# A change to a kernel

A Trainium2 kernel in raw Bass. Each change is traced through the code before it is run; then its result is given, and at the end why.

## The inputs

From the reference program:

~~~python
D_MODEL = 1024
BATCH = 1
SEQ = 256
DEPTH = 2
CTX_LEN = 256
GRID_W = 64
EPS = 1e-6
A_HEADS = 4
A_QK = 128
A_V = 256
A_WIDTH = A_HEADS * A_V
A_CHUNK = 64
F_BIAS_LO = 3.0
F_BIAS_HI = 6.0
B_HEADS = 8
B_QK = 64
B_V = 128
B_WIDTH = B_HEADS * B_V
B_QBLOCK = 128
ROPE_AXIS_DIM = B_QK // 2
ROPE_THETA = 10000.0
C_GROUPS = 4
C_GROUP_DIM = 256
C_WIDTH = C_GROUPS * C_GROUP_DIM
N_BRANCH = 3
COL_SIZES = (
    A_HEADS * A_QK, A_HEADS * A_QK, A_WIDTH, 4 * A_HEADS, A_WIDTH, A_WIDTH,
    B_HEADS * 2 * B_QK, B_HEADS * 2 * B_QK, B_WIDTH, B_WIDTH,
    C_WIDTH, C_WIDTH,
    N_BRANCH * D_MODEL,
)
D_IN = 2 * A_HEADS * A_QK + 3 * A_WIDTH + 4 * A_HEADS + 4 * B_HEADS * B_QK + 2 * B_WIDTH + 2 * C_WIDTH + N_BRANCH * D_MODEL
HEAD_DIM = 64
MEM_LEN = 256
Q_BLOCK = 128
NEG = -1e30
A_HEADS_2 = 8
A_KV_HEADS = 2
B_KV_HEADS = 2
B_WINDOW = 128
C_HEADS = 8
C_Q_RANK = 256
C_KV_RANK = 128
C_NOPE = 64
C_ROPE = 32
C_V = 64
D_HEADS = 8
D_WIN_R = 8
D_WIN_C = 16
X_HEADS = 4
def setup_inputs(seed=0):
    out = dict(first_inputs(seed))
    for name, value in second_inputs(seed + 1).items():
        if name != "x":
            out[name + "_2"] = value
    return out
def setup_inputs(seed=0):
    import zlib
    import numpy as np
    out = dict(_drawn_inputs(seed))
    spreads = {}
    factors = {'norm_w': 7.103,
     'a_norm_w': 8.0,
     'q_norm_w': 8.0,
     'k_norm_w': 8.0,
     'lambda_q1': 6.69,
     'lambda_k1': 5.162,
     'lambda_q2': 5.05,
     'lambda_k2': 6.487,
     'subln_w': 8.0,
     'g_mix_2': 3.146,
     'g_qa_2': 8.0,
     'g_ka_2': 8.0,
     'sink_b_2': 64.0,
     'g_cq_2': 8.0,
     'g_ckv_2': 8.0,
     'rpb_d_2': 4.803,
     'g_xq_2': 7.324,
     'g_mem_2': 4.435,
     'g_ffn_2': 3.16}
    for name, (base, spread) in spreads.items():
        noise = np.random.default_rng([zlib.crc32(name.encode()), seed]).standard_normal(out[name].shape)
        drawn = base * np.exp(spread * noise) if base else spread * noise
        out[name] = jnp.asarray(drawn.astype(out[name].dtype))
    for name, factor in factors.items():
        out[name] = (out[name] * factor).astype(out[name].dtype)
    return out
~~~

## The kernel

This version passes the check below. Parts that the changes do not touch are left out, as marked.

~~~python
import math
from contextlib import ExitStack
import numpy as np
import concourse.bass as bass
from concourse import mybir
F32 = mybir.dt.float32
F32R = mybir.dt.float32r
I32 = mybir.dt.int32
ALU = mybir.AluOpType
ACT = mybir.ActivationFunctionType
AX = mybir.AxisListType.X
EPS = 1e-6
# ... lines 13 to 20 left out
def plan_units():
# ... lines 22 to 82 left out
    def x_v():
        for j in range(2):
            add("x_v", [("w_xkv_2", 0, r(512 + 256 * j, 768 + 256 * j))])
    for l in range(2):
        if l == 0:
# ... lines 88 to 90 left out
            for base in (0, 768):
                for j in range(2):
                    add("ab_q", [("w_in_ab_2", 0, pairs(base, 2 * j) + pairs(base, 2 * j + 1))])
            x_v()
# ... lines 95 to 147 left out
    def wait_ge(self, signal, *events):
        if not self.real:
            return
        v = max(signal.at[event] for event in events)
        if self.seen.get(signal.name, 0) < v:
            self.seen[signal.name] = v
            self.x.wait_ge(signal.sem, v)
# ... lines 155 to 158 left out
def program(nc, wpk, xin, memt, vec, tabs, tabs2, rpb, out):
# ... lines 160 to 171 left out
    with ctx:
# ... lines 173 to 176 left out
        PS = ctx.enter_context(nc.psum_tensor("PS", [128, 8, 512], F32))
# ... lines 178 to 197 left out
        projected = signal("projected")
        pe_step = signal("pe_step")
        hi_split = signal("hi_split")
        act_step = signal("act_step")
        lo_split = signal("lo_split")
        dve_step = signal("dve_step")
# ... lines 204 to 410 left out
        def stage_of(l):
            return (("ab", "cd")[l], 0)
        def tensor_program(P):
# ... lines 414 to 419 left out
            def keep(n, b):
                for _ in range(n):
                    mm(bank(b)[:, 0:128], ident, ident)
# ... lines 423 to 537 left out
            def branch_a(l):
# ... lines 539 to 547 left out
                def first_units(lag):
                    ug, uq = place["gate", l], place["a_qk", 4 * l]
                    if l:
                        keep(11, 7)
# ... lines 552 to 574 left out
                if l:
                    keep(16, 7)
# ... lines 577 to 628 left out
            def outputs_turned(l, h):
                i0 = 2 * l
                if l and h == 3:
                    keep(9, 7)
# ... lines 633 to 684 left out
            def merge_b(l):
# ... lines 686 to 720 left out
                if l:
                    keep(7, 7)
# ... lines 723 to 769 left out
            def branch_b(l):
# ... lines 771 to 775 left out
                if l == 0:
                    keep(3, 5)
# ... lines 778 to 788 left out
                for n in range(B_BASE[l]):
                    p, kind, t_ = b_chunk(l, n)
                    i, half = divmod(t_, 2)
# ... lines 792 to 801 left out
                    if half == 0:
# ... lines 803 to 820 left out
                    proj_k(bank(b)[:, 256 * half:256 * half + 256], u, H, h_ready(l), 8, 128 * t_, ("b_" + kind, l, p, t_),
                           *([("unit", u)] if t_ == 3 else []))
            def branch_c(l):
# ... lines 824 to 826 left out
                P.wait_ge(pool_step, "half")
# ... lines 828 to 860 left out
                        if g:
                            P.wait_ge(dve_step if c else act_step, ("c_uc", l, g - 1, c))
                        else:
                            P.wait_ge(dve_step, ("m_value", l, "b", 6 + c))
                        for s in seqs:
                            for t_ in range(2):
                                t = mm(bank(2 + c)[:, 256 * s:256 * s + 256], c_u[:, 2 * s + t_, 128 * c:128 * c + 128], CS[:, t_, 512:768],
                                       t_ == 0, t_ == 1)
                        t.then_inc(*pe_step.mark(("c_f1", l, g, c)))
                return output
            def project_out(l):
                t0, N = lay(l)
                for j in range(4):
                    u = place["w_out", 4 * l + j]
                    for h in range(2):
                        P.wait_ge(dve_step, ("X", l, 2 * j + h - 2)) if j else P.wait_ge(act_step, ("m_gate", l, "c", 6 + h))
                        if l and j == 0 and h == 0:
                            keep(9, 0)
                        proj_t(bank(h)[:, 0:N], u, 128 * h, 128, H, lambda k: (dve_step, ("merged", l, k)), 0, 8, t0, N,
                               ("w_out", l, 2 * j + h), *([("unit", u)] if h else []))
                    if l == 0 and j == 0:
                        ada_turn(23)
                if l == 0:
                    keep(6, 7)
                    rstd_sums(1)
                    keep(6, 7)
                    rstd_spread(1)
            def norm_sums(name):
                P.wait_ge(act_step, ("square", name, 7))
                P.wait_ge(dve_step, ("squared", name, 6))
                if name == "gmix0":
                    P.wait_ge(dve_step, ("mem", 7))
                sums(6, [sqs[0], sqs[7]], 256, o1024[:, 0:1], 1, 0, (name, "sums"))
            def norm_spread(name):
                P.wait_ge(dve_step, (name, "root"))
                spread(6, inv, 256, 1, 0, (name, "spread"))
            def normed(name):
                return lambda k: (dve_step, (name, k))
            def mem(k):
                return dve_step, ("mem_low", k)
            def two(u, b, hl, ready, event):
                for c in range(2):
                    proj_t(bank(b)[:, 256 * c:256 * c + 256], u, 128 * c, 128, hl, ready, 0, 8, 0, 256, event, *([("unit", u)] if c else []))
            def twok(u, b, hl, ready, event):
                for i in range(2):
                    proj_k(bank(b)[:, 256 * i:256 * i + 256], u, hl, ready, 8, 128 * i, event, *([("unit", u)] if i else []))
            def resid(stage, tag, n_units, kn, cols, first_free):
                l = stage[1]
                for j in range(n_units):
                    u = place[tag, j + (n_units * l if tag == "x_o" else 0)]
                    for i in range(cols // 256):
                        b = i % 2 if cols > 256 else j % 2
                        x = (cols // 256) * j + i
                        P.wait_ge(*first_free(b)) if x < 2 else P.wait_ge(dve_step, (stage, "x", x - 2))
                        for c in range(2):
                            proj_t(bank(b)[:, 256 * c:256 * c + 256], u, 256 * i + 128 * c, 128, Y2, lambda k: (dve_step, (stage, "y", k)),
                                   0, kn, 0, 256, (stage, "x", x), *([("unit", u)] if c and i == cols // 256 - 1 else []))
            def heads(stage, n_heads, qf, kf, vf, ofun, first_s, first_t, ofree, need, between=None):
                def scores(s):
                    for h in (2 * s, 2 * s + 1):
                        need(h)
                        P.wait_ge(*freed(stage, h - 4)) if s >= 2 else first_s(h)
                    for qt in range(2):
                        for h in (2 * s, 2 * s + 1):
                            t = mm(v2(s_bank(stage, h))[:, qt], qf(h, qt), kf(h))
                            if qt:
                                t.then_inc(*pe_step.mark((stage, "s", h)))
                def denominators(p):
                    for h in (2 * p, 2 * p + 1):
                        P.wait_ge(dve_step, (stage, "rc", h))
                        ofree(h)
                    for qt in range(2):
                        for h in (2 * p, 2 * p + 1):
                            m = ofun(h).shape[0]
                            o = 0 if m == 128 else 64 * (h % 2)
                            t = mm(y_bank(stage, h)[o:o + m, 256 + 128 * qt:384 + 128 * qt], head_rc(h, qt).to_broadcast([128, m]), ident)
                            if qt:
                                t.then_inc(*pe_step.mark((stage, "den", h)))
                scores(0)
                for s in range(n_heads // 2 + 2):
                    if between:
                        between(s)
                    if s == 1:
                        keep({"ab": 8, "cd": 3, "x": 7}[stage[0]], 0 if stage[0] == "ab" else 4)
                    if s + 1 < n_heads // 2:
                        scores(s + 1)
                    if s >= 2:
                        denominators(s - 2)
                        if stage[0] == "x" and s == 2:
                            keep(6, 2)
                        for h in (2 * s - 4, 2 * s - 3):
                            P.wait_ge(act_step, (stage, "wt", h))
                        for kb in range(2):
                            for h in (2 * s - 4, 2 * s - 3):
                                t = mm(ofun(h), vf(h, kb), SMT[:, h % 2, kb], kb == 0, kb == 1)
                                if kb:
                                    t.then_inc(*pe_step.mark((stage, "pv", h)))
                    if 1 <= s <= n_heads // 2:
                        for h in (2 * s - 2, 2 * s - 1):
                            P.wait_ge(act_step, (stage, "exp", h))
                            P.wait_ge(act_step, (stage, "wt", h - 2)) if s >= 2 else first_t(h)
                            for kb in range(2):
                                for qt in range(2):
                                    t = turned(bank(4 + h % 2)[:, 256 * kb + 128 * qt:256 * kb + 128 * qt + 128],
                                               SM[h % 4][:, qt, 128 * kb:128 * kb + 128])
                            t.then_inc(*pe_step.mark((stage, "wt", h)))
            def memory(i, half, b):
                tag, j = ("x_k", "x_v")[i // 2], i % 2
                u = place[tag, j]
                if tag == "x_k":
                    proj_t(bank(b)[:, 256 * half:256 * half + 256], u, 128 * half, 128, M2, mem, 0, 8, 0, 256, (tag, 0, j),
                           *([("unit", u)] if half else []))
                else:
                    proj_k(bank(b)[:, 256 * half:256 * half + 256], u, M2, mem, 8, 128 * half, (tag, 0, j),
                           *([("unit", u)] if half else []))
            def rope(key, src, n, perm, m, b, after):
                P.wait_ge(*after)
                for i in range(n):
                    t = mm(bank(b)[0:m, 256 * i:256 * i + 256], perm[0:m, 0:m], src[0:m, i])
                t.then_inc(*pe_step.mark((key, "rot")))
            def self_attention():
                hm = normed("gmix0")
                P.wait_ge(consts_in, "second")
                u = place["ab_k", 0]
                P.wait_ge(act_step, ("x_k", 0, 0))
                two(u, 0, GA, hm, "ab_k")
                u = place["ab_v", 0]
                P.wait_ge(act_step, ("x_k", 0, 1))
                keep(5, 1)
                twok(u, 1, GA, hm, "ab_v")
                P.wait_ge(act_step, "ab_ksq")
                P.wait_ge(act_step, ("rs", "gmix0"))
                sums(6, [sqk], 256, b_ocol, 2, 0, "ab_k0_sums")
                for i in range(4):
                    kind, j = divmod(i, 2)
                    u = place["ab_q", i]
                    if i >= 2:
                        P.wait_ge(dve_step, ("ab_q", i - 2))
                    elif i == 0:
                        P.wait_ge(dve_step, "ab_k")
                    else:
                        P.wait_ge(act_step, "ab_v")
                    for c in range(2):
                        proj_t(bank(j)[:, 256 * c:256 * c + 256], u, 128 * c, 128, GA, hm, 0, 8, 0, 256, ("ab_q", i),
                               *([("unit", u)] if c else []))
                        if c == 0 and i == 0:
                            P.wait_ge(dve_step, "ab_k0_root")
                            spread(6, colS[:, 40:44], 256, 2, 0, "ab_k0_spread")
                        if c == 0 and i == 1:
                            rope("ab_k0", kraw[:, 0:1], 1, perm2, 128, 7, (dve_step, "ab_k0_norm"))
                            rope("ab_k1", kraw[:, 1:2], 1, perm2, 128, 5, (dve_step, "ab_k"))
                        if c == 0 and i == 2:
                            P.wait_ge(dve_step, ("ab_q_root", 0))
                            spread(6, colS[:, 40:48], 512, 2, 0, ("ab_q_spread", 0))
                        if c == 0 and i == 3:
                            P.wait_ge(act_step, ("ab_qsq", 1))
                            P.wait_ge(dve_step, ("ab_q_norm", 0))
                            sums(6, [tm(512, [512])], 512, b_ocol, 2, 0, ("ab_q_sums", 1))
                    if i == 1:
                        P.wait_ge(act_step, ("ab_qsq", 0))
                        sums(6, [tm(0, [512])], 512, b_ocol, 2, 0, ("ab_q_sums", 0))
                    if i == 2:
# ... lines 1023 to 1038 stand in the diff
                def kf(h):
                    return K[64 * (h % 2):64 * (h % 2) + 64, h // 8]
                def vf(h, kb):
                    o = 128 * (h // 8) + 64 * (h % 2)
                    return VV[:, kb, o:o + 64]
# ... lines 1044 to 1056 stand in the diff
                u = place["cq", 0]
                P.wait_ge(dve_step, ("dn", 0, 6))
                keep(5, 0)
                two(u, 0, GB, hm, "cq")
                norm_sums("gmix1")
                u = place["ckv", 0]
                P.wait_ge(dve_step, ("dn", 0, 7))
                proj_t(bank(1)[:, 0:256], u, 0, 128, GB, hm, 0, 8, 0, 256, "ckv")
                norm_spread("gmix1")
                P.wait_ge(dve_step, "cq_raw")
                w, v = weights(u)
                for k in range(8):
                    for n_, (a_, b_) in enumerate(((w, GB[0]), (w, GB[1]), (v, GB[0]))):
                        t = mm(bank(0)[0:32, 0:256], a_[:, k, 128:160], b_[:, k, 0:256], k == 0 and n_ == 0, k == 7 and n_ == 2)
                t.then_inc(*projected.mark("kr", ("unit", u)))
                P.wait_ge(act_step, "cq_sq")
                P.wait_ge(act_step, ("rs", "gmix1"))
                sums(6, [csq[:, 0], csq[:, 1]], 256, o256[:, 0:1], 1, 0, "cq_sums")
                for i in range(4):
                    kind, j = divmod(i, 2)
                    u = place[("d_q", "d_k")[kind], j]
                    if i >= 2:
                        P.wait_ge(dve_step, ("d_qk", i - 2))
                    else:
                        P.wait_ge(dve_step, ("kr", "ckv_raw")[j])
                    two(u, j, GB, hm, ("d_qk", i))
                    if i == 0:
                        P.wait_ge(dve_step, "cq_root")
                        spread(6, colS[:, 40:42], 256, 1, 0, "cq_spread")
                    if i == 1:
                        P.wait_ge(dve_step, "kr")
                        mm(bank(7)[64:96, 0:256], permc[64:96, 64:96], kr[64:96, 0]).then_inc(*pe_step.mark("kr_rot"))
                        P.wait_ge(dve_step, "cq_norm")
                        P.wait_ge(act_step, "ckv_sq")
                        sums(6, [ksq[:, 0]], 256, o128[:, 0:1], 1, 0, "ckv_sums")
                    if i == 2:
                        P.wait_ge(dve_step, "ckv_root")
                        spread(6, colS[:, 40:42], 256, 1, 0, "ckv_spread")
                for j in range(2):
                    u = place["d_v", j]
                    P.wait_ge(dve_step, ("d_qk", 2 + j))
                    twok(u, j, GB, hm, ("d_v", j))
                u = place["uq", 0]
                P.wait_ge(dve_step, "cq")
                for h in range(8):
                    b = h // 2 % 2
                    P.wait_ge(act_step, ("qc", h // 2 - 2) if h >= 4 else ("d_v", b))
                    proj_t(bank(b)[0:96, 256 * (h % 2):256 * (h % 2) + 256], u, 96 * h, 96, CQ, None, 0, 2, 0, 256, ("qc", h // 2),
                           *([("unit", u)] if h == 7 else []))
                    if h in (3, 5, 7):
                        i = h // 2 - 1
                        if i == 2:
                            P.wait_ge(dve_step, "qc0_rope")
                        rope(f"qc{i}", QC[:, 2 * i:2 * i + 2], 2, permc, 96, 6 + (i + 0) % 2, (act_step, ("qc", i)))
                u = place["ukv", 0]
                P.wait_ge(dve_step, "ckv")
                for h in range(8):
                    if h == 2:
                        P.wait_ge(dve_step, "qc1_rope")
                        rope("qc3", QC[:, 6:8], 2, permc, 96, 7, (act_step, ("qc", 3)))
                    b = h // 2 % 2
                    P.wait_ge(act_step, ("kc", h // 2 - 2) if h >= 4 else ("qc", 2 + b))
                    proj_t(bank(b)[0:64, 256 * (h % 2):256 * (h % 2) + 256], u, 128 * h, 64, CKV, None, 0, 1, 0, 256, ("kc", h // 2))
                w, v = weights(u)
                for i in range(2):
                    wv = lambda z: z[:, 0].rearrange("p (h c) -> p h c", c=128)[:, :, 64:128]
                    P.wait_ge(act_step, ("kc", 2 + i))
                    for n_, (a_, b_) in enumerate(((CKV[0], w), (CKV[0], v), (CKV[1], w))):
                        t = mm(bank(i), a_[:, 0, 128 * i:128 * i + 128], wv(b_), n_ == 0, n_ == 2)
                    t.then_inc(*projected.mark(("vc", i), *([("unit", u)] if i else [])))
                def qf(h, qt):
                    o = 64 * (h % 2)
                    return QC[0:96, h, 128 * qt:128 * qt + 128] if h < 8 else QD[o:o + 64, h % 8 // 2, 128 * qt:128 * qt + 128]
                def kf(h):
                    o = 64 * (h % 2)
                    return KC[0:96, h] if h < 8 else KD[o:o + 64, h % 8 // 2]
                def vf(h, kb):
                    return VC_[:, kb, h] if h < 8 else VD[:, kb, 64 * (h % 8):64 * (h % 8) + 64]
                def ofun(h):
                    return y_bank(("cd", 0), h)[64 * (h % 2):64 * (h % 2) + 64, 0:256]
                def ofree(h):
                    P.wait_ge(dve_step, (("cd", 0), "o", h // 2 - 2)) if h >= 4 else P.wait_ge(act_step, ("vc", 1))
                def need(h):
# ... lines 1140 to 1143 left out
                heads(("cd", 0), 16, qf, kf, vf, ofun, lambda h: None, lambda h: None, ofree, need)
                resid(("cd", 0), "cd_out", 4, 8, 256, lambda b: (dve_step, (("cd", 0), "o", 6 + b)))
            def freed(stage, h):
                masked = stage[0] in ("ab", "cd") and h >= 8
                return (dve_step, (stage, "masked", h)) if masked else (act_step, (stage, "exp", h))
            def second_block(l):
                if l == 0:
                    for i in range(2):
                        for half in range(2):
                            P.wait_ge(dve_step, ("X", 1, 6 + i))
                            memory(i, half, i)
# ... lines 1155 to 1167 left out
                def need(h):
# ... lines 1169 to 1173 left out
                def ofree(h):
                    if h >= 2:
                        P.wait_ge(dve_step, (("x", l), "o", h - 2))
                heads(("x", l), 4, lambda h, qt: Q[:, h, 128 * qt:128 * qt + 128], lambda h: x_keys(l, h),
                      lambda h, kb: x_values(l, h, kb), lambda h: bank(h % 2)[:, 0:256],
                      lambda h: None, lambda h: None, ofree, need)
                resid(("x", l), "x_o", 2, 4, 512, lambda b: (dve_step, (("x", l), "o", 2 + b)))
                for j in range(22):
# ... lines 1182 to 1186 left out
                    for c in range(2):
# ... lines 1188 to 1191 left out
                        if j == 0 and c == 0:
                            keep(7, gu_free)
# ... lines 1194 to 1210 left out
            keep(21, 7)
            head_keys(0)
            keep(4, 7)
# ... lines 1214 to 1218 left out
            for q in range(1, NADA):
                if q == 6:
                    keep(6, 2)
                    ada_turn(5)
                    keep(9, 2)
# ... lines 1224 to 1240 left out
            keep(6, 4)
            norm_sums("gfin")
            keep(6, 4)
            norm_spread("gfin")
        def scalar_program(A):
# ... lines 1246 to 1588 left out
                A.wait_ge(pe_step, (name, "spread"))
                act(rs2, bank(6)[:, 0:256], ACT.Copy, ("rs", name))
            def memory(i, b):
                tag, j = ("x_k", "x_v")[i // 2], i % 2
                A.wait_ge(projected, (tag, 0, j))
                act(xk[:, 2 * j:2 * j + 2] if tag == "x_k" else xv[:, :, 256 * j:256 * j + 256], v2(b), ACT.Copy, (tag, 0, j))
                if tag == "x_k":
                    used(tag, j)
            def head_tokens():
                A.wait_ge(mem_in, "head")
                for k in range(8):
                    if k == 4:
                        high(converted[0], 0)
                    act(MEM_HL[0][:, k], MEM[:, k], ACT.Copy, ("head_hi", k), scale=vcol("gmem1", k))
                high(converted[0], 1)
                convert(converted[1])
                for k in range(8):
                    if k >= 4:
                        A.wait_ge(dve_step, ("mem_squared", k - 3))
                    act(mem_sqs[k], MEM[:, k], ACT.Square, ("mem_square", k))
            def head_values(j):
                A.wait_ge(projected, ("mem_v", j))
                A.wait_ge(dve_step, "mem_root")
                A.wait_own(act_step)
                for i in range(2):
                    act(MEM[:, 4 + j + 2 * i], v2(j)[:, i], ACT.Copy, ("mem_v", j), scale=colS[:, 60 + i:61 + i])
            def heads(stage, n_heads, masked, scale, sink, between):
                def first(h):
                    P_, c = SM[h % 4], 8 * (h % 4)
                    nb, sm_ = colS[:, c + 2:c + 4], colS[:, c + 4:c + 6]
                    A.wait_ge(dve_step, (stage, "nb", h))
                    s = P_ if masked(h) else v2(s_bank(stage, h))
                    for qt in range(2):
                        act(P_[:, qt], s[:, qt], ACT.Exp, (stage, "exp", h), bias=nb[:, qt:qt + 1],
                            scale=1.0 if masked(h) else scale(h, qt), accum_out=sm_[:, qt:qt + 1])
                    if sink(h) is not None:
                        for qt in range(2):
                            act(colS[:, c + qt:c + qt + 1], vcol("sink", sink(h)), ACT.Exp, (stage, "sink", h), bias=nb[:, qt:qt + 1])
                def transposed(h):
                    A.wait_ge(pe_step, (stage, "wt", h))
                    if h >= 2:
                        A.wait_ge(pe_step, (stage, "pv", h - 2))
                    act(SMT[:, h % 2], v2(4 + h % 2), ACT.Copy, (stage, "wt", h))
                def denominators(i):
                    A.wait_ge(pe_step, (stage, "pv", last_head(stage, i)))
                    if i >= 2:
                        A.wait_ge(dve_step, (stage, "o", i - 2))
                    act(den_sb[:, i % 2], y_bank(stage, last_head(stage, i))[:, 256:512], ACT.Copy, (stage, "den", i))
                def high(i):
                    A.wait_ge(dve_step, (stage, "o", i))
                    act(Y2[0][:, i], y_sb[:, i % 2], ACT.Copy, (stage, "y", i))
                for s in range(n_heads // 2 + 2):
                    if s < n_heads // 2:
                        first(2 * s)
                        first(2 * s + 1)
                    if between:
                        between(s)
                    if s >= 2:
                        for i in outputs_of(stage, s - 2):
                            denominators(i)
                    if 1 <= s <= n_heads // 2:
                        transposed(2 * s - 2)
                        transposed(2 * s - 1)
                    if s >= 2:
                        for i in outputs_of(stage, s - 2):
                            high(i)
            def self_attention():
                A.wait_ge(projected, "ab_k")
                act(sqk, bank(0)[:, 0:256], ACT.Square, "ab_ksq")
                used("ab_k", 0)
                norm_copy("gmix0")
                A.wait_ge(projected, "ab_v")
                A.wait_ge(dve_step, ("gmix0", "root"))
                for i in range(2):
                    act(VV[:, i], v2(1)[:, i], ACT.Copy, "ab_v", scale=inv[:, i:i + 1])
                used("ab_v", 0)
                for i in range(4):
                    kind, j = divmod(i, 2)
                    A.wait_ge(projected, ("ab_q", i))
                    if kind == 0:
# ... lines 1669 to 1677 stand in the diff
                      lambda h: (h % 8) // 2 + 4 * (h % 2) if h >= 8 else None, between)
                resid_units("ab_out", 0, 4, ("ab", 0), "gxq0")
            def resid_units(tag, base, n, stage, name):
                for j in range(n):
                    if j < n - 1:
                        convert(unit_after(place[tag, base + j]))
                    for x in range(4 * j // n, 4 * (j + 1) // n):
                        A.wait_ge(dve_step, (stage, "x", x))
                        ahead(name, 2 * x)
                        ahead(name, 2 * x + 1)
                convert(unit_after(place[tag, base + n - 1]))
            def latent_attention():
                A.wait_ge(projected, "cq")
                act(csq, v2(0), ACT.Square, "cq_sq")
                used("cq", 0)
                A.wait_ge(projected, "ckv")
                act(ksq[:, 0], bank(1)[:, 0:256], ACT.Square, "ckv_sq")
                norm_copy("gmix1")
                used("ckv", 0)
                for i in range(4):
                    kind, j = divmod(i, 2)
                    A.wait_ge(projected, ("d_qk", i))
                    used(("d_q", "d_k")[kind], j)
                    if i == 1:
                        A.wait_ge(dve_step, "cq_norm")
                        act(CQ[0], cw, ACT.Copy, "cq_hi")
                    if i == 3:
                        A.wait_ge(dve_step, "ckv_norm")
                        act(CKV[0], kw, ACT.Copy, "ckv_hi")
                        exp_table()
                        A.wait_ge(dve_step, "kr_rope")
                        act(KC[64:96], kr[64:96].to_broadcast([32, 8, 256]), ACT.Copy, "kc")
                for j in range(2):
                    A.wait_ge(projected, ("d_v", j))
                    for i in range(2):
                        act(VD[:, i, 256 * j:256 * j + 256], v2(j)[:, i], ACT.Copy, ("d_v", j), scale=inv[:, i:i + 1])
                    used("d_v", j)
                for i in range(4):
                    A.wait_ge(projected, ("qc", i))
                    act(QC[0:96, 2 * i:2 * i + 2], v2(i % 2)[0:96], ACT.Copy, ("qc", i))
                for i in range(4):
                    A.wait_ge(projected, ("kc", i))
                    act(KC[0:64, 2 * i:2 * i + 2], v2(i % 2)[0:64], ACT.Copy, ("kc", i))
                for i in range(2):
                    A.wait_ge(projected, ("vc", i))
                    act(VC_[:, i].rearrange("p h c -> p (h c)"), bank(i), ACT.Copy, ("vc", i))
                def between(s):
                    if s < 4:
                        used_part(("uq", "ukv")[s // 2], 0, s % 2)
                heads(("cd", 0), 16, lambda h: h >= 8, lambda h, qt: 96.0 ** -0.5 if h < 8 else 0.125, lambda h: None, between)
                resid_units("cd_out", 0, 4, ("cd", 0), "gxq1")
            def second_block(l):
                if l == 0:
                    memory(0, 0)
                    memory(1, 1)
                    self_attention()
                else:
                    latent_attention()
                for j in range(2):
                    A.wait_ge(projected, ("xq", l, j))
                    act(Q[:, 2 * j:2 * j + 2], v2(j), ACT.Copy, ("xq", l, j))
                    used("x_q", 2 * l + j)
                heads(("x", l), 4, lambda h: False, lambda h, qt: invq[:, qt:qt + 1], lambda h: None, None)
                resid_units("x_o", 2 * l, 2, ("x", l), f"gffn{l}")
                def mid(j):
                    A.wait_ge(dve_step, ("gu", l, j))
                    act(MID[0][:, j], g_of(j)[:, 1], ACT.Copy, ("mid", l, j))
                def lows(j):
                    A.wait_ge(projected, ("gu", l, j))
                    if j >= 2:
                        A.wait_ge(dve_step, ("gu_sum", l, j - 2))
                    act(low_sums[j % 2], gu_banks(j)[:, :, 256:512], ACT.Copy, ("gu_low", l, j))
                for j in range(22):
                    lows(j)
                    used("gu", 22 * l + j)
                    if j == 1:
                        norm_copy(f"gffn{l}")
                    if j:
                        silu(l, j - 1)
                    if j >= 2:
# ... lines 1758 to 1816 left out
        def vector_program(D):
# ... lines 1818 to 2271 left out
            def heads(stage, n_heads, scale, mask, sink, between=None):
# ... lines 2273 to 2377 left out
            def self_attention():
# ... lines 2379 to 2387 left out
                for i in range(4):
# ... lines 2389 to 2394 left out
                    if i == 2:
                        D.wait_ge(pe_step, ("ab_q_sums", 0))
                        root(colS[:, 40:48], colS[:, 48:56], bank(6)[:, 0:8], ("ab_q_root", 0), more=eps8)
                        used("ab_q", 1)
# ... lines 2399 to 2407 left out
                    D.wait_ge(projected, ("ab_q", i))
                    if kind == 0:
                        D.wait_ge(act_step, ("ab_qsq", j))
                        ts(flat, bank(j), vcol("gqa"), None, ALU.mult, None, ("ab_q", i))
                    else:
                        tt(xw, v2(j), rs2x2, ALU.mult, ("ab_q", i))
                    if i != 1:
                        used("ab_q", i)
# ... lines 2416 to 2419 left out
                for j in range(2):
                    rope(f"ab_q{2 + j}", QB[:, 2 * j:2 * j + 2], tm(3584 + 512 * j, [2, 256]), 2, rope1d, 128, 5 - j)
                def between(s):
                    if 1 <= s <= 4:
                        used_part("x_v", (s - 1) // 2, (s - 1) % 2)
                heads(("ab", 0), 16, lambda h: 0.125, lambda h: winm if h >= 8 else None,
                      lambda h: (h % 8) // 2 + 4 * (h % 2) if h >= 8 else None, between)
                resid(("ab", 0), "ab_out", 0, 4, 256, "gxq0")
            def latent_attention():
# ... lines 2429 to 2483 left out
                heads(("cd", 0), 16, lambda h: 96.0 ** -0.5 if h < 8 else 0.125,
                      lambda h: BB[:, :, h % 8].rearrange("p q r k -> p q (r k)") if h >= 8 else None, lambda h: None, between)
                resid(("cd", 0), "cd_out", 0, 4, 256, "gxq1")
            def second_block(l):
# ... lines 2488 to 2507 left out
                heads(("x", l), 4, lambda h: None, lambda h: None, lambda h: None)
# ... lines 2509 to 2596 left out
        def pool_program(G):
# ... lines 2598 to 2616 left out
            def branch_b(l):
                G.wait_ge(rest_in, "all")
                if l == 0:
                    for t in range(2):
                        G.x.tensor_copy(CS[:, t, 512:641], CS[:, t, 0:129]).then_inc(*pool_step.mark())
                        G.x.tensor_copy(CS[:, t, 641:768], CS[:, t, 257:384]).then_inc(*pool_step.mark("half"))
# ... lines 2623 to 2675 left out
            def second_block(l):
                if l == 0:
# ... lines 2678 to 2685 left out
                    for j in range(2):
                        rope(f"ab_q{2 + j}", tm(3584 + 512 * j, [2, 256]), 2, rope1d, 128)
# ... lines 2688 to 2711 left out
        def sync_program(S):
# ... lines 2713 to 2743 left out
            for u in range(len(units)):
# ... lines 2745 to 2764 left out
                if u == place["ab_q", 0]:
# ... lines 2766 to 2810 left out
def tables():
# ... lines 2812 to 2843 left out
    def perm(half, dims, offs):
        P = np.zeros((128, 128))
        for o in offs:
            for k in range(dims // 2):
                P[o + k + half, o + k] = -1
                P[o + k, o + k + half] = 1
# ... lines 2850 to 2929 left out
~~~

## The check

Each version is built for the chip and then run in the instruction-level simulator with its race detector on. The run must end, and the outputs must be finite and agree with the reference within bounds. A version can fail by a data race, a semaphore race, a deadlock, NaN or inf, wrong values, a read of memory that it has not written, or a refusal by the build. The simulator fills memory that was never written with NaN and refuses most reads of bytes that still belong to an earlier tile. The race detector takes semaphore waits and drains, with what follows from them, as order. Queue order serves between TensorE's matmuls and transposes, except in the row-tile case below; on another engine it does not order a compute instruction's write after an earlier compute instruction's read, whatever the distance. It also counts as data races, when nothing orders them, two engines on one PSUM bank and 32-partition quadrant, reads included; two matmuls from different row tiles of one tiling mode into one bank and quadrant; and two Pool instructions in which different Q7 cores both read or both write the same 16 partitions, the cores being counted from each operand's start partition. A wait on an engine's compute instruction covers its earlier compute instructions. Most reads of SBUF or PSUM bytes last written under another tensor's name are refused, padding included.

## Change 1, to the kernel above

~~~diff
--- before.py
+++ after.py
@@ -1023,16 +1023,17 @@
                         rope("ab_q0", tm(2560, [2, 256]), 2, perm2, 128, 4, (dve_step, ("ab_q_norm", 0)))
                 P.wait_ge(dve_step, ("ab_q_root", 1))
                 spread(6, colS[:, 40:48], 512, 2, 0, ("ab_q_spread", 1))
+                P.wait_ge(dve_step, ("ab_q", 2))
                 for half in range(2):
-                    memory(2, half, 2)
+                    memory(2, half, 0)
                 P.wait_ge(dve_step, "ab_k0_rope")
                 rope("ab_q1", tm(3072, [2, 256]), 2, perm2, 128, 7, (dve_step, ("ab_q_norm", 1)))
                 P.wait_ge(dve_step, "ab_k1_rope")
                 rope("ab_q2", tm(3584, [2, 256]), 2, perm2, 128, 5, (dve_step, ("ab_q", 2)))
                 P.wait_ge(dve_step, "ab_q0_rope")
                 rope("ab_q3", tm(4096, [2, 256]), 2, perm2, 128, 4, (dve_step, ("ab_q", 3)))
-                for half in range(2):
-                    memory(3, half, 3)
+                P.wait_ge(dve_step, ("ab_q", 3))
+                memory(3, 0, 1)
                 def qf(h, qt):
                     p, o = h % 8, 64 * (h % 2)
                     return (Q, QB)[h // 8][o:o + 64, p // 2, 128 * qt:128 * qt + 128]
@@ -1044,13 +1045,15 @@
                 def ofun(h):
                     return y_bank(("ab", 0), h)[64 * (h % 2):64 * (h % 2) + 64, 0:256]
                 def ofree(h):
-                    P.wait_ge(dve_step, (("ab", 0), "o", h // 2 - 2) if h >= 4 else ("ab_q", 3))
+                    P.wait_ge(*((dve_step, (("ab", 0), "o", h // 2 - 2)) if h >= 4 else (act_step, ("x_v", 0, h // 2))))
                 def need(h):
                     P.wait_ge(dve_step, "ab_q1_rope" if h < 8 else "ab_q3_rope")
                     P.wait_ge(act_step, "ab_v")
-                heads(("ab", 0), 16, qf, kf, vf, ofun,
-                      lambda h: P.wait_ge(*((act_step, ("x_v", 0, h)) if h < 2 else (dve_step, ("ab_q", 3)))),
-                      lambda h: P.wait_ge(dve_step, ("ab_q3_rope", "ab_q2_rope")[h]), ofree, need)
+                def last_values(s):
+                    if s == 0:
+                        memory(3, 1, 1)
+                heads(("ab", 0), 16, qf, kf, vf, ofun, lambda h: None,
+                      lambda h: P.wait_ge(dve_step, ("ab_q3_rope", "ab_q2_rope")[h]), ofree, need, last_values)
                 resid(("ab", 0), "ab_out", 4, 8, 256, lambda b: (dve_step, (("ab", 0), "o", 6 + b)))
             def latent_attention():
                 hm = normed("gmix1")
@@ -1669,9 +1672,10 @@
                         act(tm(512 * j, [512]), bank(j), ACT.Square, ("ab_qsq", j))
                     used("ab_q", i)
                 exp_table()
-                memory(2, 2)
-                memory(3, 3)
+                memory(2, 0)
                 def between(s):
+                    if s == 0:
+                        memory(3, 1)
                     if s < 4:
                         used_part("x_v", s // 2, s % 2)
                 heads(("ab", 0), 16, lambda h: h >= 8, lambda h, qt: 0.125,
~~~

### Trace

**Step 1. The diff, hunk by hunk.**
- Tensor, end of `self_attention`: adds a wait on `("ab_q", 2)`. `memory(2, half, …)` moves from bank 2 to bank 0. A wait on `("ab_q", 3)` is added. `memory(3, …)` moves from bank 3 to bank 1, and only half 0 is issued there.
- Tensor `ofree`: for h < 4 the wait changes from dve `("ab_q", 3)` to act `("x_v", 0, h // 2)`.
- Tensor `heads` call: `first_s` becomes a no-op. A `between`, `last_values`, issues `memory(3, 1, 1)` at s == 0.
- Scalar: `memory(2, 2)` becomes `memory(2, 0)`. `memory(3, 3)` becomes `memory(3, 1)`, moved into `between(0)`.

**Step 2. Bank 0 on entry to `memory(2, half, 0)`.** The last tenant is `("ab_q", 2)`: i = 2 gives kind 1, j = 0, so `proj_t(bank(0)…)`. Its reader is the Vector line `tt(xw, v2(j), rs2x2, ALU.mult, ("ab_q", i))`. Scalar's square is under `if kind == 0`, so it read bank 0 at i = 0. Tensor has waited for that with `P.wait_ge(act_step, ("ab_qsq", 0))`. The new `P.wait_ge(dve_step, ("ab_q", 2))` closes the entry.

**Step 3. Bank 1 on entry to `memory(3, 0, 1)`.** The tenant is `("ab_q", 3)`, read by Vector. The new wait on `("ab_q", 3)` stands right before it. The Scalar square of i = 1 was waited for with `("ab_qsq", 1)`. This entry is ordered.

**Step 4. Does Scalar's copy see both halves of x_v 1?** `memory(3, 1)` waits on `projected, ("x_v", 0, 1)`. Both `proj_k` calls mark that event, as they did in the passing code, where the halves were also two calls. The body of `mark` is left out; the passing code already relied on the wait meaning the second half. Only score matmuls, which mark `pe_step`, fall between the halves.

**Step 5. Can the moved pieces deadlock?** Tensor order is `memory(3, 0, 1)`, `scores(0)`, `memory(3, 1, 1)`, `scores(1)`. Scalar order is `memory(2, 0)`, `first(0)`, `first(1)`, `memory(3, 1)`, `used_part("x_v", 0, 0)`. `first(0)` needs `(stage, "nb", 0)`, which comes from Vector after `scores(0)`. `scores(0)` needs only `ab_q1_rope` and `ab_v`. `memory(3, 1, 1)` needs the x_v 1 unit, already split for half 0. No cycle appears.

**Step 6. Score banks with `first_s` gone.** `s_bank` is left out. The old waits, x_v 0 and 1 for heads 0 and 1, match banks 2 and 3 of the old `memory` calls. Those copies no longer exist. The old `memory(2, half, 2)` entered bank 2 with no wait of its own, so the earlier tenants were already ordered. Heads 2 and 3 formerly waited on `("ab_q", 3)`, which Tensor has now met before `memory(3, 0, 1)`. If those heads instead sat on banks 0 and 1, `scores(1)` would overwrite x_v unguarded. The printed lines fit banks 0 and 1 as output banks, since `resid` guards `bank(b)` with `"o", 6 + b`.

**Step 7. Output banks.** At s = 2, `denominators(0)` calls `ofree(0)` and `ofree(1)`, both waiting on act `("x_v", 0, 0)`. At s = 3, heads 2 and 3 wait on `("x_v", 0, 1)`. With pair p on bank p % 2, each first output write is behind the copy out of that bank. From h = 4 the wait is on `"o"`. These writes are closed.

**Step 8. Is anything written to bank 0 or 1 before s = 2?** Inside `heads`, unchanged, stands:
`if s == 1: keep({"ab": 8, "cd": 3, "x": 7}[stage[0]], 0 if stage[0] == "ab" else 4)`.
For `("ab", 0)` this is `keep(8, 0)`, and `keep` is `mm(bank(b)[:, 0:128], ident, ident)`: eight matmuls into bank 0, columns 0 to 127, all four quadrants. There is no wait in `keep` itself.
Bank 0 now holds x_v half 0 in columns 0 to 255, which Scalar reads with `act(… xv[:, :, 256 * j:256 * j + 256], v2(b), ACT.Copy, (tag, 0, j))`, b = 0. Before the change bank 0 held only `("ab_q", 2)`, long read.

**Step 9. Does any Tensor wait cover that copy before the keep?** The waits after `memory(2, 1, 0)`, grouped by call, are:
- dve `ab_k0_rope`, `("ab_q_norm", 1)`, `ab_k1_rope`, `("ab_q", 2)`, `ab_q0_rope`, `("ab_q", 3)`, all Vector work on q and k;
- in `scores(0)`, `need`: dve `ab_q1_rope`, act `ab_v`, and `ab_v` precedes the copy in Scalar's order;
- in `memory(3, 0, 1)` and `memory(3, 1, 1)`: the unit's splits, and dve `("mem_low", k)`, which `memory(2, half, 0)` has already waited for;
- in `scores(1)`: `need` again, and the empty `first_s`.

Then s = 1 comes and `keep` is issued before `scores(2)`. The first act waits after the copy are `freed` for h = 4, meaning `("exp", 0)` in `scores(2)`, and `("exp", 0)` before the transposes. Both follow the keep. The old `first_s` waits on `("x_v", 0, h)` in `scores(0)` would have covered the copy, and they are removed.

**Step 10. Could a split of unit x_v 1 supply the order?** Scalar runs `memory(2, 0)`, `first(0)`, `first(1)`, `memory(3, 1)` with no conversion between them; `memory` calls `used` only for `x_k`. `used_part` follows `memory(3, 1)`, which itself needs x_v 1 projected. So Scalar's part of the x_v 1 split precedes the bank 0 copy, and a wait on it does not cover the copy. The Vector rope bodies are left out, but they work on q and k and have no printed reason to await x_v.

**Step 11. Does timing help?** The PSUM page has different engines colliding per bank and quadrant, whatever the bytes, and asks for a semaphore guard. Here both the write-after-read and the bank conflict are unordered. If the matmuls won, x_v would also be overwritten with identity values, but the detector needs only the missing order.

**Step 12. Forecast.** The bank entries, output writes and progress all hold. The one certain fault is `keep(8, 0)` at s == 1 against Scalar's copy of x_v 0 out of bank 0. It follows from the bank move together with the emptied `first_s`, and the new wait in `ofree` comes one trip too late. A data race on PSUM bank 0 is expected as the first failure.

Verdict before the run: it fails with a data race (chance of passing: 5 in 100).

### Result

The version failed with a data race.

~~~text
PsumBankConflict: PSUM bank conflict (core 0): PE WRITE(PS) and the earlier Activation READ(PS) both use PSUM bank 0, partitions 0-31, and nothing orders them: the earlier instruction is Activation instruction #1159 and engine PE is only synchronized with Activation instructions through #1157.
Prior Instruction I-18090 : ACT Activation wait:S[projected]>=372 out=[dt.float32@TM_set+6144:[[10240, 128], [512, 2], [1, 256]]] in=[dt.float32@PS_set:[[4096, 128], [1, 512]], 0, 1, 0] func=ActivationFunctionType.Copy  update:S[act_step]++1
Current Instruction I-11778 :  PE Matmult out=[dt.float32@PS_set:[[4096, 128], [1, 128]]] in=[dt.float32@T_set:[[2572, 128], [1, 128]], dt.float32@T_set:[[2572, 128], [1, 128]]] start_tensor_calc=True stop_tensor_calc=True tile_size=(128, 128) tile_position=(0, 0) 
~~~

## Trying a fix

Steps 8 and 9 found it. The PE Matmult WRITE(PS), 128 columns of bank 0, is `keep(8, 0)` at s == 1; Activation READ(PS) #1159 is the `("x_v", 0, 0)` copy, and PE is synchronized only through #1157. A wait on that copy before the keep is missing.

~~~diff
--- before.py
+++ after.py
@@ -1053,4 +1053,6 @@
                     if s == 0:
                         memory(3, 1, 1)
+                    if s == 1:
+                        P.wait_ge(act_step, ("x_v", 0, 0))
                 heads(("ab", 0), 16, qf, kf, vf, ofun, lambda h: None,
                       lambda h: P.wait_ge(dve_step, ("ab_q3_rope", "ab_q2_rope")[h]), ofree, need, last_values)
~~~

`between(1)` runs right before `keep(8, 0)`, so every keep matmul follows the copy out of bank 0. Scalar issues that copy before `first(0)` and it needs only the projection already issued, so no wait cycle arises. Bank 1 is first rewritten behind `ofree(2)`. The remaining risk is the unseen `s_bank` map: the keep's survival in the passing version suggests that bank 0 holds no scores, and heads 2 and 3 likely sit on banks 6 and 7. Chance of passing: 90 in 100.

The patched version passed the check.

The run confirms that the wait before `keep(8, 0)` supplies the missing order; the patched version was not run on a chip. It cures the fault and keeps the whole change. It only holds the filler matmuls back until the copy is done, as the old `first_s` waits did; `scores(2)` already waits for `("exp", 0)`, which Scalar issues later. The forecast's banks 6 and 7 for heads 2 and 3 guessed at left-out lines, and the pass does not prove that map.

## Why change 1 failed

The deciding rule, in the message and the Trainium skill's PSUM page, is that two engines on one bank and quadrant need an order.

Before the change, x_v 0 sat in bank 2, and bank 0's last reader was Vector's `("ab_q", 2)`, which Tensor had awaited.

A chip is exposed too: overlap raises `PSUM_COLLISION` with wrong read data, and a late copy would take overwritten x_v values. How often the two would meet is not run.

The trace in hindsight. The forecast was right. Steps 8 and 9 decided it, and they hold. Step 6 (`s_bank`) and step 7 (pair p on bank p % 2) rested on left-out lines or a guess, as did step 4 on `mark` and step 10 on the split order. The failure at `keep` confirms that nothing, the split of x_v 1 included, ordered Tensor after the copy. The pass of the patched version settles, for the checker, the doubts about races on the score and output banks and about deadlock in steps 5 to 7, though it does not show the bank maps themselves. No second fault was named.

To carry over. When a value moves to another PSUM bank and its old waits are dropped, list every later access to the new bank and its quadrants by another engine, including unchanged filler matmuls in shared helpers. Check that each one is ordered after the reader, by a wait on it or by one that covers it.
